# A change to a kernel

A Trainium2 kernel in raw Bass. Each change is traced through the code before it is run; then its result is given, and at the end why.

## The inputs

From the reference program:

~~~python
D_MODEL = 1024
BATCH = 1
SEQ = 512
DEPTH = 2
CHUNK = 64
EPS = 1e-6
GLA_HEADS = 4
GLA_DK = 64
GLA_DV = 128
GLA_GATE_RANK = 16
GLA_GATE_TAU = 16.0
GLA_QK = GLA_HEADS * GLA_DK
GLA_V = GLA_HEADS * GLA_DV
GDN_HEADS = 4
GDN_DK = 128
GDN_DV = 128
GDN_CONV = 4
GDN_QK = GDN_HEADS * GDN_DK
GDN_V = GDN_HEADS * GDN_DV
GDN_QKV = 2 * GDN_QK + GDN_V
AB_SPLITS = [GLA_QK, GLA_QK, GLA_V, GLA_GATE_RANK, GLA_V, GDN_QKV, GDN_HEADS, GDN_HEADS, GDN_V]
AB_IN = sum(AB_SPLITS)
AB_MIX = GLA_V + GDN_V
SWA_Q_HEADS = 16
SWA_KV_HEADS = 4
SWA_GROUP = SWA_Q_HEADS // SWA_KV_HEADS
SWA_HEAD_DIM = 64
WINDOW = 128
WIN_CHUNKS = WINDOW // CHUNK
ROPE_THETA = 10000.0
SWA_SPLITS = [SWA_Q_HEADS * SWA_HEAD_DIM, SWA_KV_HEADS * SWA_HEAD_DIM, SWA_KV_HEADS * SWA_HEAD_DIM]
SWA_IN = sum(SWA_SPLITS)
SWA_OUT = SWA_Q_HEADS * SWA_HEAD_DIM
N_EXPERTS = 16
N_GROUPS = 4
EXPERTS_PER_GROUP = N_EXPERTS // N_GROUPS
TOPK_GROUPS = 1
TOP_K = 2
D_EXPERT = 512
N_EVEN = (DEPTH + 1) // 2
~~~

The reference program's inputs, by name, type and shape:

~~~text
x: float32 [1, 512, 1024]
c: float32 [1, 1024]
positions: int32 [1, 512]
router_w: float32 [1024, 16]
router_bias: float32 [16]
ada_w: float32 [2, 1024, 6144]
ada_b: float32 [2, 6144]
norm_mix: float32 [2, 1024]
norm_ffn: float32 [2, 1024]
ab_w_in: float32 [1, 1024, 3608]
gla_gate_w2: float32 [1, 16, 256]
gla_gate_b: float32 [1, 256]
gla_norm: float32 [1, 128]
gdn_conv: float32 [1, 4, 1536]
gdn_a_log: float32 [1, 4]
gdn_dt_bias: float32 [1, 4]
gdn_norm: float32 [1, 128]
ab_w_out: float32 [1, 1024, 1024]
swa_w_in: float32 [1, 1024, 1536]
swa_q_norm: float32 [1, 64]
swa_k_norm: float32 [1, 64]
swa_sinks: float32 [1, 16]
swa_w_out: float32 [1, 1024, 1024]
moe_w_gate: float32 [2, 16, 1024, 512]
moe_w_up: float32 [2, 16, 1024, 512]
moe_w_down: float32 [2, 16, 512, 1024]
~~~

## The kernel

This version passes the check below. Parts that the changes do not touch are left out, as marked.

~~~python
import itertools
from contextlib import ExitStack
import concourse.bass as bass
import numpy as np
from concourse import mybir
P = 128
SEQ, D = 512, 1024
TT = SEQ // P
KD = D // P
CHUNK = 64
EPS = 1e-6
HEADS = 4
GLA_DK, DV = 64, 128
RANK = 16
QW, NQ, NKV, HD = 1024, 16, 4, 64
# ... lines 16 to 78 left out
class Steps:
    def __init__(self, sem, names, credit=0):
        self.sem, self.names, self.n, self.credit, self.k = sem, list(names), len(names), credit, 0
    def at(self, t, name):
        return (t + self.credit) * self.n + self.names.index(name) + 1
    def one(self, name):
        assert self.names[self.k % self.n] == name, (self.names[self.k % self.n], name)
        self.k += 1
        return 1
def build_block(nc, a, out):
    ctx = ExitStack()
    with ctx:
        def sem(name):
            return ctx.enter_context(nc.semaphore(name))
# ... lines 93 to 103 left out
        ring, x, hT, early_mod, const, par, work = (area[name] for name, _ in AREAS)
# ... lines 105 to 112 left out
        ps = ctx.enter_context(nc.psum_tensor("ps", [P, 8, 512], F32))
# ... lines 114 to 120 left out
        def carve(which, *shape, rounded=False):
            n = int(np.prod(shape))
            t = (area_r if rounded else area)[which]
            o = top[which]
            top[which] = o + n
            assert top[which] <= (NPAR if which == "par" else NWORK), (which, top[which])
            v = t[:, o:o + n]
            if len(shape) == 2:
                v = v.rearrange("p (a b) -> p a b", a=shape[0])
            elif len(shape) == 3:
                v = v.rearrange("p (a b c) -> p a b c", a=shape[0], b=shape[1])
            elif len(shape) == 4:
                v = v.rearrange("p (a b c d) -> p a b c d", a=shape[0], b=shape[1], c=shape[2])
            return v
        def bank(b, *shape):
            v = ps[:, b, :]
            if len(shape) == 2:
                v = v[:, 0:shape[0] * shape[1]].rearrange("p (a b) -> p a b", a=shape[0])
            elif len(shape) == 3:
                v = v[:, 0:shape[0] * shape[1] * shape[2]].rearrange("p (a b c) -> p a b c", a=shape[0], b=shape[1])
            return v
# ... lines 142 to 146 left out
        gdn_gain = carve("par", DV)
# ... lines 148 to 156 left out
        ss = carve("par", TT)
        var = carve("par", TT)
        rstd = carve("par", TT)
# ... lines 160 to 193 left out
        sums_in = [sem(f"sums_in{n}") for n in range(3)]
# ... lines 195 to 214 left out
        init_dve = sem("init_dve")
        GATE_PE = Steps(sem("gla_gate_pe"), ["gaT", "z", "cums"])
        GATE_ACT = Steps(sem("gla_gate_act"), ["abs", "e", "l", "eb", "enb", "ekb"])
        GATE_DVE = Steps(sem("gla_gate_dve"), ["gaT", "g", "zg"])
        GLP_PE = Steps(sem("gla_prep_pe"), ["qkT", "A", "u0", "u1"])
        GLP_DVE = Steps(sem("gla_prep_dve"), ["qd", "kz", "ku"])
        GLA_PE = Steps(sem("gla_pe"), ["o", "int0", "int1"])
        GLA_DVE = Steps(sem("gla_dve"), ["A", "s0", "s1"])
        GLN_PE = Steps(sem("gla_norm_pe"), ["oT"])
        GLN_ACT = Steps(sem("gla_norm_act"), ["ss0", "ss1", "ss2", "ss3", "root", "oT0", "oT1", "oT2", "oT3"])
        GLN_DVE = Steps(sem("gla_norm_dve"), ["var", "n1", "n2", "n3", "rstd", "on0", "on1", "on2", "on3"])
        PRE_DVE = Steps(sem("gdn_pre_dve"), ["u", "au", "mx", "g", "lnb", "lk", "lq", "lbk", "pre", "colj"])
        PRE_ACT = Steps(sem("gdn_pre_act"), ["e", "l", "expa", "lnss", "exp"])
        PRE_PE = Steps(sem("gdn_pre_pe"), ["cum"])
        tiles, levels = range(TT), range(1, 6)
        MAT_PE = Steps(sem("gdn_mat_pe"), [f"{n}{t}" for t in tiles for n in ("rows", "kk")] + [f"x0{t}" for t in tiles])
        MAT_ACT = Steps(sem("gdn_mat_act"), [f"{n}{t}" for n in ("exp", "x0") for t in tiles])
        MAT_DVE = Steps(sem("gdn_mat_dve"), [f"{n}{t}" for n in ("rep", "d", "at", "level0", "xt0", "level1") for t in tiles])
        INV_PE = Steps(sem("gdn_inv_pe"), [f"{n}{l}{t}" for l in levels for n in ("p", "y") for t in tiles])
        INV_ACT = Steps(sem("gdn_inv_act"), [f"p{l}{t}" for l in levels for t in tiles])
# ... lines 235 to 246 stand in the diff
        ROPE_DVE = Steps(sem("rope_dve"), ["pos", "ang", "k1", "k2", "r1", "r2", "r3", "r", "c1", "c2", "c3", "c"])
# ... lines 248 to 250 left out
        QK_DVE = Steps(sem("qk_dve"), ["ss", "var", "n1", "n2", "n3", "rstd", "a", "b", "c", "rope"])
# ... lines 252 to 254 left out
        SCO_ACT = Steps(sem("scores_act"), ["es", "exp"])
        VAL_PE = Steps(sem("values_pe"), ["t0"] + [x_ for n in range(1, 8) for x_ in (f"t{n}", f"v{n - 1}")] + ["v7", "oT"])
        VAL_DVE = Steps(sem("values_dve"), ["den", "rec", "o"])
        VAL_ACT = Steps(sem("values_act"), [f"t{n}" for n in range(8)] + ["oT"])
        RT_DVE = Steps(sem("router_dve"), ["e1", "sc", "sel", "psum", "pmax", "best", "other", "gs", "gmax", "geq", "gw",
                                           "gmw", "gdiff", "selm", "max1", "eq1", "w1", "mw1", "mk1", "selm2",
                                           "max2", "eq2", "w2", "mw2", "mk2", "own", "ownred", "wsum", "wrec", "wgt",
                                           "at", "pos", "l1", "l2", "l3", "place", "cols", "half", "spread", "far", "dest", "rows",
                                           "fl", "key", "top8", "nov", "ent", "enti", "ei", "ovl"])
        RT_PE = Steps(sem("router_pe"), ["logits", "pos", "tot", "tab"])
        RT_ACT = Steps(sem("router_act"), ["exp"])
# ... lines 266 to 323 left out
        def rows(w, n):
# ... lines 325 to 342 left out
        qd = carve("work", 2, 2, P)
        ku = carve("work", 2, 2, 256)
# ... lines 345 to 349 left out
        rep = carve("work", 2, HEADS, P)
        ex = carve("work", HEADS, P)
        xt = carve("work", TT, HEADS, P)
# ... lines 353 to 359 stand in the diff
        spare = ring[:, 2:4].rearrange("p s k f -> p (s k f)")
        at, lev_at, xx, pm = (spare[:, 2048 * n:2048 * n + 2048].rearrange("p (t a b) -> p t a b", t=TT, a=HEADS) for n in range(4))
        prep = spare[:, 0:6144].rearrange("p (n s a b) -> p n s a b", n=6, s=2, a=HEADS)
        u_b, wt_b, qd_b, qkt = (prep[:, n] for n in range(4))
        ku_b = spare[:, 4096:6144].rearrange("p (s c a b) -> p s c a b", s=2, c=2, a=HEADS)
        top["work"] = max(gla_end, top["work"])
        pzb = carve("work", TT, 512)
# ... lines 367 to 371 left out
        g_b = carve("work", TT, HEADS)
# ... lines 373 to 376 left out
        lq = carve("work", TT, HEADS)
        lbk = carve("work", TT, HEADS)
        pre = carve("work", 5, TT, HEADS)
        pexp = carve("work", 5, TT, HEADS)
# ... lines 381 to 416 left out
        junk = mod[:, 1536:2048]
        res_tmp = mod[:, 0:512]
        oT = hT
# ... lines 420 to 423 left out
        sm = [carve("work", NQ, 256), pq.rearrange("p t (a b) -> p (t a) b", b=256)]
# ... lines 425 to 498 left out
        def quarter(i):
            c, w, at_ = split_chunks[i // 4]
            k = slice(2 * (i % 4), 2 * (i % 4) + 2)
            high = area_r["work"][:, at_ + D * (i % 3):at_ + D * (i % 3) + D].rearrange("p (k f) -> p k f", k=2)
            return ring[:, c % RING, k, 0:w], high[:, :, 0:w], area_r["ring"][:, c % RING, k, 0:w]
        def quarter_used(i):
            chunk, q = i // 4, i % 4
            if q < 3:
# ... lines 507 to 512 stand in the diff
        AB_COLS = [0, C_GA, 512, C_QKVB, C_QKVB + 512, C_QKVB + 1024, C_ZA, C_ZB]
        AB_KIND = ["qk", "small", "v", "f0", "f1", "f2", "za", "zb"]
        jobs = [(n, t, AB_KIND[n]) for n in range(8) for t in range(TT)]
        emptied, counts = [], {"s": 0, "v": 0}
        for j, (n, t, kind) in enumerate(jobs):
# ... lines 518 to 523 left out
        for j, _ in enumerate(swa_jobs):
# ... lines 525 to 528 left out
        def emptier(j):
            e, k = emptied[j]
            st = proj_act if e == "s" else proj_dve
            return st.sem, st.at(k, "ev")
# ... lines 533 to 535 left out
        def rotations(multiply, t, which):
            for n in which:
                for xh, at_ in head_parts(t):
                    src = xh[:, :, 0:32] if n in (0, 3) else xh[:, :, 32:64]
# ... lines 540 to 650 left out
            sp.wait_ge(COL_PE.sem, COL_PE.at(0, "cols"))
# ... lines 652 to 689 left out
                pool.wait_ge(RT_DVE.sem, RT_DVE.at(l, "rows"))
# ... lines 691 to 768 left out
        def _(pe):
            mm = nc.tensor.matmul
            def turn(dst, src, k=P):
                return nc.tensor.transpose(dst, src, ident[0:k, 0:k])
# ... lines 773 to 779 left out
                pe.wait_ge(FIRST_DVE.sem, FIRST_DVE.at(0, "rep"))
# ... lines 781 to 790 left out
            def mod_sums(l, lo, hi):
                S, banks = MOD_PE[l], MOD_BANKS[l]
                for r in range(lo, hi):
                    if r >= len(banks):
                        pe.wait_ge(MOD_ACT[l].sem, MOD_ACT[l].at(0, f"r{r - len(banks)}"))
                    mm(bank(banks[r % len(banks)]), cst("ones"), mod[:, 2048 + 512 * r:2048 + 512 * r + 512], start=True, stop=True
                       ).then_inc(S.sem, S.one(f"r{r}"))
# ... lines 798 to 801 left out
                ins.then_inc(COL_PE.sem, COL_PE.one("cols"))
# ... lines 803 to 832 left out
                    ins.then_inc(conv_pe.sem, conv_pe.one("ss"))
# ... lines 834 to 893 left out
                pe.wait_ge(GLP_DVE.sem, GLP_DVE.at(t, "ku"))
# ... lines 895 to 901 left out
            def gla():
# ... lines 903 to 906 left out
                for t in range(TT):
# ... lines 908 to 910 left out
                    for hd in range(HEADS):
                        ins = mm(bank(t)[:, cols(hd)], at_g[:, hd], pv[:, t, cols(hd)], start=(hd == 0), stop=False,
                                 skip_group_check=True)
                    ins.then_inc(GLA_PE.sem, GLA_PE.one("o"))
                    for c in range(2):
# ... lines 916 to 918 left out
                            pe.wait_ge(GLA_DVE.sem, GLA_DVE.at(t, "s0"))
                        r = slice(CHUNK * c, CHUNK * c + CHUNK)
                        for f in range(2):
                            ins = mm(bank(t)[r, 256 * f:256 * f + 256], qd[:, t % 2, f, r], st_g[:, f], start=False, stop=(f == 1),
                                     skip_group_check=True)
# ... lines 924 to 930 left out
                    ins.then_inc(GLN_PE.sem, GLN_PE.one("oT"))
# ... lines 932 to 939 left out
            def gdn_inverses():
# ... lines 941 to 949 left out
                for t in range(TT):
                    pe.wait_ge(MAT_DVE.sem, MAT_DVE.at(0, f"xt0{t}"))
                    for hd in range(HEADS):
                        ins = turn(bank(t)[:, cols(hd)], xt[:, t, hd])
                    ins.then_inc(MAT_PE.sem, MAT_PE.one(f"x0{t}"))
                for l in range(1, 6):
# ... lines 956 to 964 left out
                    for t in range(TT):
                        pe.wait_ge(INV_ACT.sem, INV_ACT.at(0, f"p{l}{t}"))
                        for hd in range(HEADS):
                            ins = mm(bank(4 + t)[:, cols(hd)], pm[:, t, hd], xt[:, t, hd], start=True, stop=True)
                        if l < 5:
                            for hd in range(HEADS):
# ... lines 971 to 991 stand in the diff
                ins.then_inc(GDP_PE.sem, GDP_PE.one("kv"))
# ... lines 993 to 1036 stand in the diff
                if t >= 2:
                    pe.wait_ge(TN_ACT_EV.sem, TN_ACT_EV.at(u - 2, "ev"))
                    pe.wait_ge(TN_DVE_EV.sem, TN_DVE_EV.at(u - 2, "ev"))
                for half, name in enumerate(("lo", "hi")):
                    for k in range(4):
                        kk = 4 * half + k
                        ins = turn(bank(4 + 2 * (t % 2) + half)[:, cols(k)], h[:, t, kk * P:kk * P + P])
# ... lines 1044 to 1114 left out
            def values(t):
# ... lines 1116 to 1119 left out
                        pe.wait_ge(VAL_ACT.sem, VAL_ACT.at(t - 1, "oT"))
# ... lines 1121 to 1124 left out
                pe.wait_ge(SCO_ACT.sem, SCO_ACT.at(t, "exp"))
# ... lines 1126 to 1128 left out
                for n in range(8):
# ... lines 1130 to 1132 left out
                    for hh in range(2):
                        hd = 2 * n + hh
                        o = bank(6 + hd // 8)[:, HD * (hd % 8):HD * (hd % 8) + HD]
                        kv = slice(256 + HD * (n // 2), 256 + HD * (n // 2) + HD)
# ... lines 1137 to 1146 left out
                ins.then_inc(VAL_PE.sem, VAL_PE.one("oT"))
# ... lines 1148 to 1161 left out
            def router(l):
                def ranks(n):
                    ids = mk12[:, n].rearrange("p t e -> p (t e)")
                    mm(bank(2)[:, 0:64], cst("before"), ids, start=(n == 0), stop=False, skip_group_check=True)
                    for u in range(1, TT):
                        ins = mm(bank(2)[:, NE * u:64], cst("ones"), ids[:, 0:64 - NE * u], start=False, stop=(n == 1 and u == TT - 1),
                                 skip_group_check=True)
# ... lines 1169 to 1289 left out
            nc.tensor.drain().then_inc(phase_done, 1)
# ... lines 1291 to 1304 stand in the diff
            nc.tensor.drain().then_inc(phase_done, 1)
# ... lines 1306 to 1323 left out
        def _(act):
            def f(out, in_, fn=ACT.Copy, **kw):
                return nc.scalar.activation(out, in_, fn, **kw)
            tables = itertools.count()
            def table(fn):
                n = next(tables)
                r = slice(32 * (n // TT), 32 * (n // TT) + 1)
                f(table_out[r, n % TT:n % TT + 1], cst("ones", 0, 1)[r], fn)
# ... lines 1332 to 1348 left out
                act.wait_ge(norm_dve.sem, norm_dve.at(0, "var"))
# ... lines 1350 to 1354 left out
                act.wait_ge(RN_DVE.sem, RN_DVE.at(t, "var"))
                f(rstd[:, c], var[:, c], ACT.Abs_reciprocal_sqrt).then_inc(RN_ACT.sem, RN_ACT.one("rs"))
            def row_norm(t):
                act.wait_ge(RN_DVE.sem, RN_DVE.at(t, "rstd"))
# ... lines 1359 to 1365 left out
            def put_mod(l, lo, hi):
                S, banks = MOD_ACT[l], MOD_BANKS[l]
                for r in range(lo, hi):
                    act.wait_ge(MOD_PE[l].sem, MOD_PE[l].at(0, f"r{r}"))
                    f(mod[:, 2048 + 512 * r:2048 + 512 * r + 512], bank(banks[r % len(banks)])).then_inc(S.sem, S.one(f"r{r}"))
# ... lines 1371 to 1400 left out
                    f(junk_wide, x[:, t], ACT.Square, accum_out=ss[:, t:t + 1]).then_inc(TN_ACT.sem, TN_ACT.one("ss"))
                    if t == TT - 1:
                        put_away(t - 1)
                    act.wait_ge(TN_DVE.sem, TN_DVE.at(u, "var"))
# ... lines 1405 to 1410 left out
            def project_ab():
# ... lines 1412 to 1419 left out
                        act.wait_ge(conv_pe.sem, conv_pe.at(ct - 2, "ss"))
                    f(conv_sq[:, ct % 2], qkvT[:, ct, 3:3 + SEQ], ACT.Square).then_inc(conv_act.sem, conv_act.one("sq"))
                for n in range(8):
                    for q in range(4):
                        if 4 * n + q + 2 < 32:
                            high_part(q0 + 4 * n + q + 2)
                        if q == 3:
                            for t in range(TT):
                                j, kind = 4 * n + t, AB_KIND[n]
                                if emptied[j][0] == "s":
                                    act.wait_ge(proj_pe.sem, proj_pe.at(j, "job"))
                                    src = bank(t)
# ... lines 1432 to 1447 left out
            def gla():
# ... lines 1449 to 1457 left out
                f(enb_all, ps[:, 4:8, 0:256], ACT.Exp, scale=-1.0 / 16).then_inc(GATE_ACT.sem, GATE_ACT.one("enb"))
                f(ekb_all, ps[:, 4:8, 256:512], ACT.Exp, scale=1.0 / 16).then_inc(GATE_ACT.sem, GATE_ACT.one("ekb"))
                table(ACT.Abs_reciprocal_sqrt)
                for t in range(TT):
                    act.wait_ge(GLA_PE.sem, GLA_PE.at(t, "int1"))
                    for hd in range(HEADS):
                        ins = f(gla_sq[:, t, cols(hd)], bank(t)[:, cols(hd)], ACT.Square,
                                accum_out=sm_g[:, 0, HEADS * t + hd:HEADS * t + hd + 1])
                    ins.then_inc(GLN_ACT.sem, GLN_ACT.one(f"ss{t}"))
                act.wait_ge(GLN_DVE.sem, GLN_DVE.at(0, "var"))
                f(sm_g[:, 2], sm_g[:, 1], ACT.Abs_reciprocal_sqrt).then_inc(GLN_ACT.sem, GLN_ACT.one("root"))
                for t in range(TT):
                    act.wait_ge(GLN_PE.sem, GLN_PE.at(t, "oT"))
                    f(oT[:, 0:HEADS, cols(t)], bank(4 + t, HEADS, P)).then_inc(GLN_ACT.sem, GLN_ACT.one(f"oT{t}"))
            def gdn_pre():
                act.wait_ge(PRE_DVE.sem, PRE_DVE.at(0, "au"))
                f(pre_l, pre_a, ACT.Exp, scale=-1.0).then_inc(PRE_ACT.sem, PRE_ACT.one("e"))
                act.wait_ge(PRE_ACT.sem, PRE_ACT.at(0, "e"))
                f(pre_l, pre_l, ACT.Ln, bias=1.0).then_inc(PRE_ACT.sem, PRE_ACT.one("l"))
                f(nexpa, a_log, ACT.Exp).then_inc(PRE_ACT.sem, PRE_ACT.one("expa"))
# ... lines 1478 to 1483 stand in the diff
                    f(pm[:, t], pm[:, t], ACT.Exp).then_inc(MAT_ACT.sem, MAT_ACT.one(f"exp{t}"))
# ... lines 1485 to 1487 left out
                for l in range(1, 6):
                    for t in range(TT):
                        act.wait_ge(INV_PE.sem, INV_PE.at(0, f"p{l}{t}"))
# ... lines 1491 to 1525 stand in the diff
                    if t == 0:
# ... lines 1527 to 1535 left out
            def qk_stats(t):
                if t:
                    act.wait_ge(QK_DVE.sem, QK_DVE.at(t - 1, "ss"))
                for n in range(3):
                    act.wait_ge(*emptier(NJ + 3 * t + n))
                f(sq2[:, 0:QW], pq[:, t], ACT.Square)
                f(sq2[:, QW:1280], pkv[:, t, 0:256], ACT.Square).then_inc(QK_ACT.sem, QK_ACT.one("sq"))
                act.wait_ge(QK_DVE.sem, QK_DVE.at(t, "var"))
                f(qk_s[:, 2, t], qk_s[:, 1, t], ACT.Abs_reciprocal_sqrt).then_inc(QK_ACT.sem, QK_ACT.one("root"))
            def put_q(t):
# ... lines 1546 to 1550 left out
                for par_ in range(2):
                    src = bank(6, 2, 2, P)[64 * par_:64 * par_ + 64, 0]
# ... lines 1553 to 1562 left out
                ins.then_inc(SCO_ACT.sem, SCO_ACT.one("exp"))
# ... lines 1564 to 1579 left out
                    act.wait_ge(VAL_PE.sem, VAL_PE.at(t, "oT"))
                    f(oT[:, :, cols(t)], ps[:, 4:6].rearrange("p b (k n) -> p (b k) n", k=4)).then_inc(VAL_ACT.sem, VAL_ACT.one("oT"))
# ... lines 1582 to 1606 left out
                f(r_e, bank(LOGIT_BANK, TT, NE), ACT.Exp, scale=-1.0).then_inc(RT_ACT.sem, RT_ACT.one("exp"))
# ... lines 1608 to 1665 left out
            f(junk_wide[:, 0:KD], cond, ACT.Exp, scale=-1.0).then_inc(cond_act.sem, cond_act.one("exp"))
# ... lines 1667 to 1674 left out
            act.wait_ge(phase_done, 3 * 2)
            gdn_pre()
# ... lines 1677 to 1687 stand in the diff
            nc.scalar.drain().then_inc(phase_done, 1)
# ... lines 1689 to 1692 left out
            table(ACT.Abs_reciprocal_sqrt)
# ... lines 1694 to 1712 left out
        def _(dve):
            v = nc.vector
            def newton(st, r, y, vr, t1, last="rstd"):
                v.tensor_tensor(t1, y, y, ALU.mult).then_inc(st.sem, st.one("n1"))
                dve.wait_ge(st.sem, st.at(r, "n1"))
                v.tensor_tensor(t1, t1, vr, ALU.mult).then_inc(st.sem, st.one("n2"))
                dve.wait_ge(st.sem, st.at(r, "n2"))
                v.tensor_scalar(t1, t1, -0.5, 1.5, ALU.mult, ALU.add).then_inc(st.sem, st.one("n3"))
                dve.wait_ge(st.sem, st.at(r, "n3"))
                v.tensor_tensor(y, y, t1, ALU.mult).then_inc(st.sem, st.one(last))
                dve.wait_ge(st.sem, st.at(r, last))
# ... lines 1724 to 1748 left out
                dve.wait_ge(cond_act.sem, cond_act.at(0, "exp"))
# ... lines 1750 to 1756 left out
                v.tensor_copy(cond_rep, cond[:, 4:8].unsqueeze(2).to_broadcast([P, 4, P])).then_inc(S.sem, S.one("rep"))
# ... lines 1758 to 1780 left out
                v.tensor_scalar(var[:], ss[:], 1.0 / D, EPS, ALU.mult, ALU.add).then_inc(norm_dve.sem, norm_dve.one("var"))
                dve.wait_ge(norm_dve.sem, norm_dve.at(0, "var"))
# ... lines 1783 to 1801 left out
                dve.wait_ge(COL_PE.sem, COL_PE.at(0, "cols"))
# ... lines 1803 to 1809 left out
                v.tensor_scalar(var[:, c], ss[:, c], 1.0 / D, EPS, ALU.mult, ALU.add).then_inc(RN_DVE.sem, RN_DVE.one("var"))
                dve.wait_ge(RN_DVE.sem, RN_DVE.at(t, "var"))
                dve.wait_ge(RN_ACT.sem, RN_ACT.at(t, "rs"))
# ... lines 1813 to 1819 left out
            def project_ab():
# ... lines 1821 to 1837 left out
                for n in range(8):
                    for q in range(4):
# ... lines 1840 to 1843 left out
                        if q == 3:
                            for t in range(TT):
                                j, kind = 4 * n + t, AB_KIND[n]
                                if emptied[j][0] == "v":
                                    dve.wait_ge(proj_pe.sem, proj_pe.at(j, "job"))
                                    src = bank(t)
                                    dst = {"qk": pqk[:, t], "v": pv[:, t]}.get(kind)
                                    if kind == "small":
                                        dst, src = psm[:, t], src[:, 0:24]
# ... lines 1853 to 1857 left out
                dve.wait_ge(conv_pe.sem, conv_pe.at(7, "ss"))
# ... lines 1859 to 1869 left out
                ins.then_inc(GATE_DVE.sem, GATE_DVE.one("zg"))
# ... lines 1871 to 1877 left out
                                       op0=ALU.mult, op1=ALU.mult).then_inc(GLP_DVE.sem, GLP_DVE.one("qd"))
# ... lines 1879 to 1886 left out
                ins.then_inc(GLP_DVE.sem, GLP_DVE.one("ku"))
            def gla():
# ... lines 1889 to 1892 left out
                for t in range(TT):
# ... lines 1894 to 1897 left out
                    for c in range(2):
                        dve.wait_ge(GLA_PE.sem, GLA_PE.at(t, f"int{c}"))
                        for hd in range(HEADS):
                            f, r = hd // 2, slice(64 * (hd % 2), 64 * (hd % 2) + 64)
# ... lines 1902 to 1911 left out
                v.tensor_scalar(sm_g[:, 1], sm_g[:, 0], 1.0 / DV, EPS, ALU.mult, ALU.add).then_inc(GLN_DVE.sem, GLN_DVE.one("var"))
                dve.wait_ge(GLN_ACT.sem, GLN_ACT.at(0, "root"))
                dve.wait_ge(GLN_DVE.sem, GLN_DVE.at(0, "var"))
                newton(GLN_DVE, 0, sm_g[:, 2], sm_g[:, 1], sm_g[:, 3])
                for t in range(TT):
                    for hd in range(HEADS):
                        n = HEADS * t + hd
# ... lines 1919 to 1934 stand in the diff
                v.tensor_copy(pre_u[:, :, 4:8], psm[:, :, 20:24]).then_inc(D_.sem, D_.one("u"))
# ... lines 1936 to 1942 left out
                v.scalar_tensor_tensor(out=g_b, in0=pre_a[:, :, 0:4], scalar=-1.0,
                                               in1=nexpa.unsqueeze(1).to_broadcast([P, TT, HEADS]), op0=ALU.mult, op1=ALU.mult).then_inc(D_.sem, D_.one("g"))
# ... lines 1945 to 1948 left out
                v.tensor_scalar(lq, ssk[:, :, 0:4], -0.5, float(-0.5 * np.log(DV)), ALU.mult, ALU.add).then_inc(D_.sem, D_.one("lq"))
                dve.wait_ge(D_.sem, D_.at(0, "lq"))
# ... lines 1951 to 1960 left out
                dve.wait_ge(PRE_ACT.sem, PRE_ACT.at(0, "exp"))
            def level(l):
                return cst("lev", P * l, P).unsqueeze(1).to_broadcast([P, HEADS, P])
            def gdn_inverses():
# ... lines 1965 to 1980 left out
                for t in range(TT):
                    dve.wait_ge(MAT_DVE.sem, MAT_DVE.at(0, f"level0{t}"))
                    v.tensor_tensor(xt[:, t], ident.unsqueeze(1).to_broadcast([P, HEADS, P]), lev_at[:, t], ALU.subtract
# ... lines 1984 to 1988 left out
                for l in range(1, 6):
                    for t in range(TT):
# ... lines 1991 to 1993 left out
                        v.tensor_tensor(xt[:, t], xt[:, t], bank(4 + t, HEADS, P), ALU.subtract).then_inc(INV_DVE.sem, INV_DVE.one(f"xt{l}{t}"))
                        if l < 5:
                            v.tensor_tensor(xx[:, t], xx[:, t], bank(t, HEADS, P), ALU.subtract).then_inc(INV_DVE.sem, INV_DVE.one(f"x{l}{t}"))
                            v.tensor_tensor(lev_at[:, t], at[:, t], level(l + 1), ALU.mult).then_inc(INV_DVE.sem, INV_DVE.one(f"level{l}{t}"))
# ... lines 1998 to 2004 stand in the diff
                                                 in1=cst("incl_bias"), op0=ALU.add, op1=ALU.add)
                ins.then_inc(S.sem, S.one("d"))
# ... lines 2007 to 2019 stand in the diff
                ins.then_inc(S.sem, S.one("ku"))
            def by_token(n, t, r=slice(0, P)):
# ... lines 2022 to 2066 stand in the diff
                c = slice(t, t + 1)
                dve.wait_ge(TN_ACT.sem, TN_ACT.at(u, "ss"))
                v.tensor_scalar(var[:, c], ss[:, c], 1.0 / D, EPS, ALU.mult, ALU.add).then_inc(TN_DVE.sem, TN_DVE.one("var"))
                dve.wait_ge(TN_DVE.sem, TN_DVE.at(u, "var"))
                dve.wait_ge(TN_ACT.sem, TN_ACT.at(u, "root"))
                newton(TN_DVE, u, rstd[:, c], var[:, c], nt1[:, c])
                v.scalar_tensor_tensor(out=hx_tmp, in0=x[:, t], scalar=rstd[:, c], in1=scale,
# ... lines 2074 to 2164 left out
                v.tensor_reduce(qk_s[:, 0, t], sq2.rearrange("p (a b) -> p a b", a=20), AX.X, ALU.add).then_inc(Q.sem, Q.one("ss"))
                dve.wait_ge(Q.sem, Q.at(t, "ss"))
                v.tensor_scalar(qk_s[:, 1, t], qk_s[:, 0, t], 1.0 / HD, EPS, ALU.mult, ALU.add).then_inc(Q.sem, Q.one("var"))
                dve.wait_ge(Q.sem, Q.at(t, "var"))
# ... lines 2169 to 2216 left out
                    dve.wait_ge(SCO_ACT.sem, SCO_ACT.at(t, "exp"))
# ... lines 2218 to 2223 left out
                        dve.wait_ge(VAL_PE.sem, VAL_PE.at(t - 1, "oT"))
# ... lines 2225 to 2249 left out
                dve.wait_ge(RT_ACT.sem, RT_ACT.at(l, "exp"))
# ... lines 2251 to 2298 left out
                pick(0, bank(2)[:, 0:64]).then_inc(R.sem, R.one("at"))
                dve.wait_ge(R.sem, R.at(l, "at"))
# ... lines 2301 to 2312 left out
                                at_col.unsqueeze(2).to_broadcast([P, 8, 64]), ALU.is_equal).then_inc(R.sem, R.one("cols"))
# ... lines 2314 to 2316 left out
                dve.wait_ge(R.sem, R.at(l, "cols"))
# ... lines 2318 to 2327 left out
                v.tensor_scalar(row_i[:], dest_i[:], 1, None, ALU.logical_shift_right).then_inc(R.sem, R.one("rows"))
# ... lines 2329 to 2445 left out
            for z_ in (kz, ku, at_g):
                v.memset(z_, 0.0)
            v.memset(st_g, 0.0).then_inc(init_dve, 1)
            dve.wait_ge(init_dve, 2)
            gla()
# ... lines 2451 to 2470 stand in the diff
            v.drain().then_inc(phase_done, 1)
            experts(0)
# ... lines 2473 to 2516 left out
~~~

## The check

Each version is built for the chip and then run in the instruction-level simulator with its race detector on. The run must end, and the outputs must be finite and agree with the reference within bounds. A version can fail by a data race, a semaphore race, a deadlock, NaN or inf, wrong values, a read of memory that it has not written, or a refusal by the build. The simulator fills memory that was never written with NaN and refuses most reads of bytes that still belong to an earlier tile.

## Change 1, to the kernel above

~~~diff
--- before.py
+++ after.py
@@ -235,12 +235,13 @@
         INV_DVE = Steps(sem("gdn_inv_dve"), [f"{n}{l}{t}" for l in levels for t in tiles
                                              for n in (("xt", "x", "level") if l < 5 else ("xt", ))])
         GDP_PE = Steps(sem("gdn_prep_pe"), ["rows", "kq", "kv", "uw"])
-        GDP_ACT = Steps(sem("gdn_prep_act"), ["exp", "eq", "wT"])
-        GDP_DVE = Steps(sem("gdn_prep_dve"), ["rep", "d", "qk", "qd", "ku", "kb", "vb", "u"])
-        GDN_DVE = Steps(sem("gdn_dve"), ["vn0", "s0", "vn1", "s1", "zg", "var", "n1", "n2", "n3", "rstd", "on"])
+        GDP_ACT = Steps(sem("gdn_prep_act"), ["rep", "exp", "eq", "wT", "u"])
+        GDP_DVE = Steps(sem("gdn_prep_dve"), ["kb", "vb", "d", "qk", "qd", "ku"])
+        GDN_DVE = Steps(sem("gdn_dve"), ["vn0", "s0", "vn1", "s1"])
+        GDH_DVE = Steps(sem("gdn_norm_dve"), ["zg", "var", "n1", "n2", "n3", "rstd", "on"])
         GDN_ACT = Steps(sem("gdn_act"), ["ss", "rs"])
         GDO_ACT = Steps(sem("gdn_out_act"), ["oT"])
-        GDN_PE = Steps(sem("gdn_pe"), ["ws0", "o0", "up0", "ws1", "o1", "up1"])
+        GDN_PE = Steps(sem("gdn_pe"), ["ws0", "up0", "ws1", "up1", "o"])
         GDO_PE = Steps(sem("gdn_out_pe"), ["oT"])
         outp_pe = Steps(sem("outp_pe"), ["job"])
         outp_dve = Steps(sem("outp_dve"), ["tmp", "x"])
@@ -353,7 +354,7 @@
         kb_b = carve("work", HEADS, P)
         vb_b = carve("work", HEADS, P)
         vn = carve("work", HEADS, P)
-        st_b = carve("work", HEADS, P)
+        st_b = carve("work", 3, HEADS, P)
         zg_b = carve("work", HEADS, P)
         on_b = carve("work", HEADS, P)
         sm_b = carve("work", 5, HEADS)
@@ -507,6 +508,7 @@
                 return Q_PE.sem, Q_PE.at(3 * chunk + q, "used")
             return proj_pe.sem, proj_pe.at(4 * chunk + 3, "job")
         LOGIT_BANK = 3
+        O_BANKS = (0, 5)
         GATE_BANK, UP_BANK, TURN_BANK, Y_BANK, X_BANK = 3, 0, 1, 4, 6
         def cols(t):
             return slice(P * t, P * t + P)
@@ -971,21 +973,22 @@
                                 ins = mm(bank(t)[:, cols(hd)], xt[:, t, hd], pm[:, t, hd], start=True, stop=True)
                         ins.then_inc(INV_PE.sem, INV_PE.one(f"y{l}{t}"))
                 pe.wait_ge(INV_DVE.sem, INV_DVE.at(0, f"xt5{TT - 1}"))
-            def gdn_prep(t):
-                pe.wait_ge(GDP_DVE.sem, GDP_DVE.at(t, "rep"))
-                if t:
-                    pe.wait_ge(GDP_ACT.sem, GDP_ACT.at(t - 1, "eq"))
+            def gdn_rows(t):
+                pe.wait_ge(GDP_ACT.sem, GDP_ACT.at(t, "rep"))
                 for hd in range(HEADS):
                     mm(bank(1)[:, cols(hd)], rep[:, 0, hd], cst("tri"), start=True, stop=False)
                     ins = mm(bank(1)[:, cols(hd)], rep[:, 1, hd], ident, start=False, stop=True)
                 ins.then_inc(GDP_PE.sem, GDP_PE.one("rows"))
+            def gdn_kq(t):
                 if t:
-                    pe.wait_ge(GDP_DVE.sem, GDP_DVE.at(t - 1, "u"))
+                    pe.wait_ge(GDP_DVE.sem, GDP_DVE.at(t - 1, "qk"))
                 for hd in range(HEADS):
                     ins = mm(bank(3)[:, cols(hd)], qkvT[:, 4 + hd, tok(t)], qkvT[:, hd, tok(t)], start=True, stop=True)
                 ins.then_inc(GDP_PE.sem, GDP_PE.one("kq"))
+            def gdn_kv(t):
                 if t:
-                    pe.wait_ge(GDP_ACT.sem, GDP_ACT.at(t - 1, "wT"))
+                    pe.wait_ge(GDP_DVE.sem, GDP_DVE.at(t - 1, "ku"))
+                    pe.wait_ge(GDP_ACT.sem, GDP_ACT.at(t - 1, "u"))
                 for b, f in ((6, 4), (7, 8)):
                     for hd in range(HEADS):
                         ins = turn(bank(b)[:, cols(hd)], qkvT[:, f + hd, tok(t)])
@@ -993,44 +996,59 @@
             def gdn_solve(t):
                 pe.wait_ge(GDP_DVE.sem, GDP_DVE.at(t, "vb"))
                 for hd in range(HEADS):
-                    mm(bank(3)[:, cols(hd)], xt[:, t, hd], vb_b[:, hd], start=True, stop=True)
+                    mm(bank(2)[:, cols(hd)], kb_b[:, hd], xt[:, t, hd], start=True, stop=True)
                 for hd in range(HEADS):
-                    ins = mm(bank(6)[:, cols(hd)], kb_b[:, hd], xt[:, t, hd], start=True, stop=True)
+                    ins = mm(bank(7)[:, cols(hd)], xt[:, t, hd], vb_b[:, hd], start=True, stop=True)
                 ins.then_inc(GDP_PE.sem, GDP_PE.one("uw"))
             def turn_output_b(t):
-                pe.wait_ge(GDN_DVE.sem, GDN_DVE.at(t, "on"))
-                if t:
-                    pe.wait_ge(GDO_ACT.sem, GDO_ACT.at(t - 1, "oT"))
+                pe.wait_ge(GDH_DVE.sem, GDH_DVE.at(t, "on"))
                 for hd in range(HEADS):
-                    ins = turn(bank(2)[:, cols(hd)], on_b[:, hd])
+                    ins = turn(bank(O_BANKS[t % 2])[:, cols(hd)], on_b[:, hd])
                 ins.then_inc(GDO_PE.sem, GDO_PE.one("oT"))
+            def gdn_out(t):
+                if t >= 2:
+                    pe.wait_ge(GDO_ACT.sem, GDO_ACT.at(t - 2, "oT"))
+                o, b = bank(O_BANKS[t % 2]), t % 2
+                for hd in range(HEADS):
+                    mm(o[:, cols(hd)], qkt[:, b, hd], vn[:, hd], start=(hd == 0), stop=False, skip_group_check=True)
+                for c in range(2):
+                    r = slice(CHUNK * c, CHUNK * c + CHUNK)
+                    for hd in range(HEADS):
+                        ins = mm(o[r, cols(hd)], qd_b[:, b, hd, r], st_b[:, (2 * t + c) % 3, hd], start=False, stop=True, skip_group_check=True)
+                ins.then_inc(GDN_PE.sem, GDN_PE.one("o"))
             def gdn(t):
-                b = t % 2
-                if t + 1 < TT:
-                    gdn_prep(t + 1)
-                if t:
-                    turn_output_b(t - 1)
+                b, ahead = t % 2, t + 1 < TT
                 pe.wait_ge(GDP_ACT.sem, GDP_ACT.at(t, "wT"))
-                if t:
-                    pe.wait_ge(GDN_DVE.sem, GDN_DVE.at(t - 1, "on"))
-                    pe.wait_ge(GDN_ACT.sem, GDN_ACT.at(t - 1, "ss"))
                 for c in range(2):
                     r = slice(CHUNK * c, CHUNK * c + CHUNK)
                     if c:
                         pe.wait_ge(GDN_DVE.sem, GDN_DVE.at(t, "s0"))
+                    elif t:
+                        pe.wait_ge(GDN_DVE.sem, GDN_DVE.at(t - 1, "s1"))
                     for hd in range(HEADS):
-                        ins = mm(bank(4)[r, cols(hd)], wt_b[:, b, hd, r], st_b[:, hd], start=True, stop=True)
+                        ins = mm(bank(4)[r, cols(hd)], wt_b[:, b, hd, r], st_b[:, (2 * t + c) % 3, hd], start=True, stop=True)
                     ins.then_inc(GDN_PE.sem, GDN_PE.one(f"ws{c}"))
+                    if c == 0 and ahead:
+                        gdn_rows(t + 1)
+                    if c == 1 and ahead:
+                        gdn_kv(t + 1)
+                    if not ahead:
+                        if c == 0:
+                            pe.wait_ge(sums_in[0], 16)
+                        mod_sums(0, 2 * c, 2 * c + 2)
+                    if c == 1 and t:
+                        turn_output_b(t - 1)
                     pe.wait_ge(GDN_DVE.sem, GDN_DVE.at(t, f"vn{c}"))
+                    if c == 0:
+                        pe.wait_ge(GDP_DVE.sem, GDP_DVE.at(t, "ku"))
                     for hd in range(HEADS):
-                        mm(bank(0)[r, cols(hd)], qd_b[:, b, hd, r], st_b[:, hd], start=True, stop=False)
-                        ins = mm(bank(0)[r, cols(hd)], qkt[:, b, hd, r], vn[:, hd], start=False, stop=True)
-                    ins.then_inc(GDN_PE.sem, GDN_PE.one(f"o{c}"))
-                    for hd in range(HEADS):
-                        ins = mm(bank(5)[:, cols(hd)], ku_b[:, b, c, hd], vn[:, hd], start=True, stop=True)
+                        ins = mm(bank(4)[:, cols(hd)], ku_b[:, b, c, hd], vn[:, hd], start=True, stop=True)
                     ins.then_inc(GDN_PE.sem, GDN_PE.one(f"up{c}"))
-                if t + 1 < TT:
+                    if c == 0 and ahead:
+                        gdn_kq(t + 1)
+                if ahead:
                     gdn_solve(t + 1)
+                gdn_out(t)
             def turn_tile(l, t):
                 u = TT * l + t
                 pe.wait_ge(TN_DVE.sem, TN_DVE.at(u, "h"))
@@ -1291,14 +1309,14 @@
             pe.wait_ge(phase_done, 3 * 2)
             gdn_pre()
             gdn_inverses()
-            gdn_prep(0)
+            gdn_rows(0)
+            gdn_kq(0)
+            gdn_kv(0)
             gdn_solve(0)
             for t in range(TT):
                 gdn(t)
-            pe.wait_ge(sums_in[0], 16)
-            mod_sums(0, 0, 4)
+            mod_sums(0, 4, 8)
             turn_output_b(TT - 1)
-            mod_sums(0, 4, 8)
             nc.tensor.drain().then_inc(phase_done, 1)
             pe.wait_ge(phase_done, 3 * 3)
             project_out(0)
@@ -1478,6 +1496,7 @@
                 f(ssk, ssk, ACT.Ln).then_inc(PRE_ACT.sem, PRE_ACT.one("lnss"))
                 act.wait_ge(PRE_DVE.sem, PRE_DVE.at(0, "pre"))
                 f(pexp, pre, ACT.Exp).then_inc(PRE_ACT.sem, PRE_ACT.one("exp"))
+                gdn_rep(0)
             def gdn_inverses():
                 for t in range(TT):
                     act.wait_ge(MAT_DVE.sem, MAT_DVE.at(0, f"d{t}"))
@@ -1491,35 +1510,52 @@
                         if l > 1:
                             act.wait_ge(INV_PE.sem, INV_PE.at(0, f"y{l - 1}{t}"))
                         f(pm[:, t], bank(t, HEADS, P)).then_inc(INV_ACT.sem, INV_ACT.one(f"p{l}{t}"))
+            def gdn_rep(t):
+                if t:
+                    act.wait_ge(GDP_PE.sem, GDP_PE.at(t - 1, "rows"))
+                else:
+                    act.wait_ge(PRE_DVE.sem, PRE_DVE.at(0, "lq"))
+                for n, src in enumerate((g_b, lq)):
+                    ins = f(rep[:, n], src[:, t].unsqueeze(2).to_broadcast([P, HEADS, P]))
+                ins.then_inc(GDP_ACT.sem, GDP_ACT.one("rep"))
             def gdn_prep(t):
                 b = t % 2
                 act.wait_ge(GDP_DVE.sem, GDP_DVE.at(t, "d"))
                 f(ex, ex, ACT.Exp).then_inc(GDP_ACT.sem, GDP_ACT.one("exp"))
                 if t >= 2:
-                    act.wait_ge(GDN_PE.sem, GDN_PE.at(t - 2, "up1"))
+                    act.wait_ge(GDN_PE.sem, GDN_PE.at(t - 2, "o"))
                 f(qd_b[:, b], bank(1, HEADS, P), ACT.Exp).then_inc(GDP_ACT.sem, GDP_ACT.one("eq"))
             def gdn_solve(t):
                 act.wait_ge(GDP_PE.sem, GDP_PE.at(t, "uw"))
-                f(wt_b[:, t % 2], bank(6, HEADS, P)).then_inc(GDP_ACT.sem, GDP_ACT.one("wT"))
+                f(wt_b[:, t % 2], bank(2, HEADS, P)).then_inc(GDP_ACT.sem, GDP_ACT.one("wT"))
+                f(u_b[:, t % 2], bank(7, HEADS, P)).then_inc(GDP_ACT.sem, GDP_ACT.one("u"))
             def put_output_b(t):
                 act.wait_ge(GDO_PE.sem, GDO_PE.at(t, "oT"))
-                f(oT[:, HEADS:2 * HEADS, cols(t)], bank(2, HEADS, P)).then_inc(GDO_ACT.sem, GDO_ACT.one("oT"))
+                f(oT[:, HEADS:2 * HEADS, cols(t)], bank(O_BANKS[t % 2], HEADS, P)).then_inc(GDO_ACT.sem, GDO_ACT.one("oT"))
+            def gdn_root(t):
+                act.wait_ge(GDN_PE.sem, GDN_PE.at(t, "o"))
+                for hd in range(HEADS):
+                    ins = f(junk[:, cols(hd)], bank(O_BANKS[t % 2])[:, cols(hd)], ACT.Square, accum_out=sm_b[:, 0, hd:hd + 1])
+                ins.then_inc(GDN_ACT.sem, GDN_ACT.one("ss"))
+                act.wait_ge(GDH_DVE.sem, GDH_DVE.at(t, "var"))
+                f(sm_b[:, 2], sm_b[:, 1], ACT.Abs_reciprocal_sqrt).then_inc(GDN_ACT.sem, GDN_ACT.one("rs"))
             def gdn(t):
-                if t + 1 < TT:
+                ahead = t + 1 < TT
+                if t:
+                    gdn_root(t - 1)
+                if ahead:
+                    table(ACT.Exp)
                     gdn_prep(t + 1)
+                else:
+                    put_mod(0, 0, 4)
                 if t:
                     put_output_b(t - 1)
-                if t + 1 < TT:
+                if ahead:
                     gdn_solve(t + 1)
-                table(ACT.Abs_reciprocal_sqrt)
-                act.wait_ge(GDN_PE.sem, GDN_PE.at(t, "o1"))
-                for hd in range(HEADS):
-                    ins = f(junk[:, cols(hd)], bank(0)[:, cols(hd)], ACT.Square, accum_out=sm_b[:, 0, hd:hd + 1])
-                ins.then_inc(GDN_ACT.sem, GDN_ACT.one("ss"))
-                act.wait_ge(GDN_DVE.sem, GDN_DVE.at(t, "var"))
-                f(sm_b[:, 2], sm_b[:, 1], ACT.Abs_reciprocal_sqrt).then_inc(GDN_ACT.sem, GDN_ACT.one("rs"))
-                if t + 1 < TT:
-                    table(ACT.Exp)
+                if t + 2 < TT:
+                    gdn_rep(t + 2)
+                if ahead:
+                    table(ACT.Abs_reciprocal_sqrt)
             def project_swa():
                 for jj, (n, t) in enumerate(swa_jobs):
                     j = NJ + jj
@@ -1677,11 +1713,12 @@
             gdn_inverses()
             gdn_prep(0)
             gdn_solve(0)
+            gdn_rep(1)
             for t in range(TT):
                 gdn(t)
-            put_mod(0, 0, 4)
+            gdn_root(TT - 1)
+            put_mod(0, 4, 8)
             put_output_b(TT - 1)
-            put_mod(0, 4, 8)
             act.drain().then_inc(phase_done, 1)
             act.wait_ge(phase_done, 3 * 3)
             norm_tiles(0)
@@ -1919,16 +1956,6 @@
                         ins = v.scalar_tensor_tensor(out=on_g[:, t, hd], in0=bank(t)[:, cols(hd)], scalar=sm_g[:, 2, n:n + 1],
                                                      in1=on_g[:, t, hd], op0=ALU.mult, op1=ALU.mult)
                     ins.then_inc(GLN_DVE.sem, GLN_DVE.one(f"on{t}"))
-            def head_norm(st, st_act, t, sm, o, zg, on, exp_name):
-                dve.wait_ge(st_act.sem, st_act.at(t, "ss"))
-                v.tensor_scalar(sm[:, 1], sm[:, 0], 1.0 / DV, EPS, ALU.mult, ALU.add).then_inc(st.sem, st.one("var"))
-                dve.wait_ge(st_act.sem, st_act.at(t, exp_name))
-                dve.wait_ge(st.sem, st.at(t, "var"))
-                newton(st, t, sm[:, 2], sm[:, 1], sm[:, 3])
-                for hd in range(HEADS):
-                    ins = v.scalar_tensor_tensor(out=on[:, hd], in0=o[:, cols(hd)], scalar=sm[:, 2, hd:hd + 1],
-                                                 in1=zg[:, hd], op0=ALU.mult, op1=ALU.mult)
-                ins.then_inc(st.sem, st.one("on"))
             def gdn_pre():
                 D_ = PRE_DVE
                 v.tensor_tensor(pre_u[:, :, 0:4], psm[:, :, 16:20], dt_bias.unsqueeze(1).to_broadcast([P, TT, HEADS]), ALU.add)
@@ -1998,7 +2025,7 @@
                     if l < 5:
                         mix_sides(1)
             def gdn_prep_decays(t):
-                S, b = GDP_DVE, t % 2
+                S = GDP_DVE
                 dve.wait_ge(GDP_PE.sem, GDP_PE.at(t, "rows"))
                 for hd in range(HEADS):
                     ins = v.scalar_tensor_tensor(out=ex[:, hd], in0=bank(1)[:, cols(hd)], scalar=colj[:, t, hd:hd + 1],
@@ -2007,13 +2034,12 @@
             def gdn_prep_products(t):
                 S, b = GDP_DVE, t % 2
                 if t >= 2:
-                    dve.wait_ge(GDN_PE.sem, GDN_PE.at(t - 2, "up1"))
+                    dve.wait_ge(GDN_PE.sem, GDN_PE.at(t - 2, "o"))
                 dve.wait_ge(GDP_PE.sem, GDP_PE.at(t, "kq"))
                 dve.wait_ge(GDP_ACT.sem, GDP_ACT.at(t, "exp"))
                 v.tensor_tensor(qkt[:, b], bank(3, HEADS, P), ex, ALU.mult).then_inc(S.sem, S.one("qk"))
                 dve.wait_ge(GDP_ACT.sem, GDP_ACT.at(t, "eq"))
                 v.tensor_tensor(qd_b[:, b], qkvT[:, 0:4, 3 + P * t:3 + P * t + P], qd_b[:, b], ALU.mult).then_inc(S.sem, S.one("qd"))
-                dve.wait_ge(GDP_PE.sem, GDP_PE.at(t, "kv"))
                 for c in range(2):
                     r = slice(CHUNK * c, CHUNK * c + CHUNK)
                     ins = v.tensor_tensor(ku_b[r, b, c], bank(6, HEADS, P)[r], by_token(2, t, r), ALU.mult)
@@ -2022,45 +2048,52 @@
                 return pexp[r, n, t].unsqueeze(2).to_broadcast([r.stop - r.start, HEADS, P])
             def gdn_prep_solve(t):
                 S = GDP_DVE
+                dve.wait_ge(GDP_PE.sem, GDP_PE.at(t, "kv"))
+                if t:
+                    dve.wait_ge(GDP_PE.sem, GDP_PE.at(t - 1, "uw"))
                 v.tensor_tensor(kb_b, bank(6, HEADS, P), by_token(1, t), ALU.mult).then_inc(S.sem, S.one("kb"))
                 v.tensor_tensor(vb_b, bank(7, HEADS, P), by_token(0, t), ALU.mult).then_inc(S.sem, S.one("vb"))
-            def gdn_rep(t):
-                for n, src in enumerate((g_b, lq)):
-                    ins = v.tensor_copy(rep[:, n], src[:, t].unsqueeze(2).to_broadcast([P, HEADS, P]))
-                ins.then_inc(GDP_DVE.sem, GDP_DVE.one("rep"))
-            def gdn_u(t):
-                dve.wait_ge(GDP_PE.sem, GDP_PE.at(t, "uw"))
-                v.tensor_copy(u_b[:, t % 2], bank(3, HEADS, P)).then_inc(GDP_DVE.sem, GDP_DVE.one("u"))
+            def head_gate(t):
+                v.tensor_tensor(zg_b, pzb[:, t].rearrange("p (a b) -> p a b", a=HEADS),
+                                gdn_gain.unsqueeze(1).to_broadcast([P, HEADS, P]), ALU.mult).then_inc(GDH_DVE.sem, GDH_DVE.one("zg"))
+            def head_variance(t):
+                dve.wait_ge(GDN_ACT.sem, GDN_ACT.at(t, "ss"))
+                v.tensor_scalar(sm_b[:, 1], sm_b[:, 0], 1.0 / DV, EPS, ALU.mult, ALU.add).then_inc(GDH_DVE.sem, GDH_DVE.one("var"))
+            def head_norm(t):
+                S = GDH_DVE
+                dve.wait_ge(S.sem, S.at(t, "var"))
+                dve.wait_ge(GDN_ACT.sem, GDN_ACT.at(t, "rs"))
+                newton(S, t, sm_b[:, 2], sm_b[:, 1], sm_b[:, 3])
+                if t:
+                    dve.wait_ge(GDO_PE.sem, GDO_PE.at(t - 1, "oT"))
+                for hd in range(HEADS):
+                    ins = v.scalar_tensor_tensor(out=on_b[:, hd], in0=bank(O_BANKS[t % 2])[:, cols(hd)], scalar=sm_b[:, 2, hd:hd + 1],
+                                                 in1=zg_b[:, hd], op0=ALU.mult, op1=ALU.mult)
+                ins.then_inc(S.sem, S.one("on"))
             def gdn(t):
                 S, b, ahead = GDN_DVE, t % 2, t + 1 < TT
-                dve.wait_ge(GDP_DVE.sem, GDP_DVE.at(t, "u"))
+                dve.wait_ge(GDP_ACT.sem, GDP_ACT.at(t, "u"))
                 for c in range(2):
                     r = slice(CHUNK * c, CHUNK * c + CHUNK)
+                    k = 2 * t + c
                     dve.wait_ge(GDN_PE.sem, GDN_PE.at(t, f"ws{c}"))
                     v.tensor_tensor(vn[r], u_b[r, b], bank(4, HEADS, P)[r], ALU.subtract).then_inc(S.sem, S.one(f"vn{c}"))
-                    if ahead:
-                        if c == 0:
-                            gdn_prep_decays(t + 1)
-                        else:
-                            gdn_prep_solve(t + 1)
+                    if c == 0 and t:
+                        head_variance(t - 1)
+                    if c == 1 and ahead:
+                        gdn_prep_solve(t + 1)
+                        gdn_prep_decays(t + 1)
                     dve.wait_ge(GDN_PE.sem, GDN_PE.at(t, f"up{c}"))
                     for hd in range(HEADS):
-                        ins = v.scalar_tensor_tensor(out=st_b[:, hd], in0=st_b[:, hd], scalar=pexp[:, 3 + c, t, hd:hd + 1],
-                                                     in1=bank(5)[:, cols(hd)], op0=ALU.mult, op1=ALU.add)
+                        ins = v.scalar_tensor_tensor(out=st_b[:, (k + 1) % 3, hd], in0=st_b[:, k % 3, hd], scalar=pexp[:, 3 + c, t, hd:hd + 1],
+                                                     in1=bank(4)[:, cols(hd)], op0=ALU.mult, op1=ALU.add)
                     ins.then_inc(S.sem, S.one(f"s{c}"))
+                    if c == 0 and t:
+                        head_norm(t - 1)
                     dve.wait_ge(S.sem, S.at(t, f"s{c}"))
-                    if ahead and c == 0:
-                        gdn_prep_products(t + 1)
                 if ahead:
-                    gdn_u(t + 1)
-                if t + 2 < TT:
-                    gdn_rep(t + 2)
-                v.tensor_tensor(zg_b, pzb[:, t].rearrange("p (a b) -> p a b", a=HEADS),
-                                gdn_gain.unsqueeze(1).to_broadcast([P, HEADS, P]), ALU.mult).then_inc(S.sem, S.one("zg"))
-                dve.wait_ge(S.sem, S.at(t, "zg"))
-                if t:
-                    dve.wait_ge(GDO_PE.sem, GDO_PE.at(t - 1, "oT"))
-                head_norm(S, GDN_ACT, t, sm_b, bank(0), zg_b, on_b, "rs")
+                    gdn_prep_products(t + 1)
+                head_gate(t)
             def norm_tile(l, t):
                 u = TT * l + t
                 shift, scale = mod[:, 3 * D:4 * D], mod[:, 4 * D:5 * D]
@@ -2451,20 +2484,19 @@
             v.drain().then_inc(phase_done, 1)
             dve.wait_ge(phase_done, 3 * 2)
             v.memset(vn, 0.0)
-            v.memset(st_b, 0.0).then_inc(init_dve, 1)
+            v.memset(st_b[:, 0], 0.0).then_inc(init_dve, 1)
             dve.wait_ge(init_dve, 3)
             gdn_pre()
             gdn_inverses()
             v.memset(ku_b, 0.0).then_inc(init_dve, 1)
-            gdn_rep(0)
+            gdn_prep_solve(0)
             gdn_prep_decays(0)
             dve.wait_ge(init_dve, 4)
             gdn_prep_products(0)
-            gdn_prep_solve(0)
-            gdn_u(0)
-            gdn_rep(1)
             for t in range(TT):
                 gdn(t)
+            head_variance(TT - 1)
+            head_norm(TT - 1)
             v.drain().then_inc(phase_done, 1)
             dve.wait_ge(phase_done, 3 * 3)
             project_out(0)
~~~

### Trace

1. Diff, in order.
- Semaphores: GDP_ACT gains rep and u. GDP_DVE becomes kb, vb, d, qk, qd, ku. The norm steps move to GDH_DVE. GDN_PE becomes ws0, up0, ws1, up1, o.
- `st_b` grows to three slots. `O_BANKS = (0, 5)` is new.
- PE: prep is split into rows (bank 1), kq (bank 3) and kv (6, 7). Solve writes w to bank 2 and u to bank 7. ws and up share bank 4. The output product and its transpose share bank 0 or 5. `mod_sums` 0..3 move inside the last tile.
- ACT: writes `rep` and copies u; root and put_mod are reordered. The first rep sits at the end of `gdn_pre`.
- DVE: rep and u leave; head norm is split and trails one tile; prep is reordered; only slot 0 of `st_b` is zeroed.

2. Do the names match the emission order?
- DVE prologue: kb, vb, d, qk, qd, ku. In `gdn(t)`: prep_solve, decays, products, the same order.
- ACT: rep(0), exp, eq, wT, u, rep(1); then per tile exp, eq, wT, u, rep(t+2). This fits modulo five.
- GDN_PE: ws0, up0, ws1, up1, o.
- GDH: zg(0) ends tile 0; var, n1..on for 0 follow in tile 1, then zg(1).

All asserts hold.

3. State slots.
- t=0: ws0 reads slot 0, s0 writes 1, ws1 reads 1, s1 writes 2. `gdn_out(0)` reads 0 and 1.
- t=1: ws0 reads 2, s0 writes (2+1)%3 = 0. That overwrites a slot `gdn_out(0)` reads, but s0(1) waits up0(1), which PE issues after out(0), and matmuls complete in program order.
- t=3: k=6 and 7 use slots 0 and 1, and s1 writes 2.

Each slot is written before its read, slot 0 by `v.memset(st_b[:, 0], 0.0)`. `vn` is also safe: vn0(t+1) waits ws0(t+1), behind out(t).

4. Bank 4. ws0 is written, DVE reads it for vn0, and PE waits vn0 before up0. DVE reads up0 for s0, and PE waits s0 before ws1. vn1 and s1 repeat this, and ws0(t+1) waits `GDN_DVE.at(t - 1, "s1")`. Reuse is ordered.

5. Accumulation in the output bank. Only hd=0 has start, over all 128 partitions. By the Trainium skill's PSUM page this clears the bank's bits on all four quadrants. hd 1..3 find clear bits and overwrite; the chunk products then add. The transpose into that bank waits `on`, which follows DVE's reads and, through ss and var, ACT's squares. out(2) into bank 0 waits oT(0). Correct.

6. Banks 1, 2, 3, 6, 7 for tiles 1 to 3.
- rows(t+1) waits rep(t+1), which ACT issues after eq(t); d(t) precedes exp(t) there. Bank 1 is free.
- kq(t+1) waits qk(t). kv(t+1) waits ku(t) and u(t).
- uw(t+1) to bank 2 follows PE's wait on wT(t); to bank 7 it follows vb(t+1).

Ordered.

7. Deadlock at t=3? PE: ws0, sums 0 and 1, vn0, ku(3), up0, s0, ws1, sums 2 and 3, turn(2). ACT: root(2) needs o(2) and var(2), and DVE issues var(2) after vn0(3). ACT then does put_mod 0..3 and put_output_b(2). DVE's on(2) needs rs(2) and comes before s1(3). Even if a sum waits for an earlier put_mod, ACT reaches it after var(2), which needs vn0(3) and ACT's own ss(2). No cycle shows.

8. Which PSUM reads may be open when PE writes `mod_sums(0, 0, 2)` at t=3, c=0? PE has waited wT(3) and s1(2), then `sums_in[0]`. It waits vn0(3) and ku(3) only afterwards.
- Bank 3: DVE issues qk(3) in `gdn_prep_products(3)`, after s1(2). Neither wT(3) nor s1(2) covers that read.
- Bank 6: ku(3) likewise reads it after s1(2), uncovered.
- Bank 7: ACT issues the u(3) copy after wT(3), uncovered.
- Bank 4: holds ws0(3), which vn0(3) has still to read.
- Bank 0: holds o(2), still needed by root(2) and on(2).
- Bank 5: later written by out(3), which waits only oT(1), not the put_mod read.
- Banks 1 and 2: eq(3) and wT(3) are covered.

So the first two rounds need banks from {1, 2}. `MOD_BANKS` is defined in lines left out, and the diff does not alter it.

9. What does the passing code allow for that list? Its PE issued rounds 0..3 after up1(3), then `turn_output_b(3)` into bank 2.
- That turn waited on(3) and oT(2), not MOD_ACT. A sum in bank 2 could be overwritten before put_mod read it, and oT(2)'s read was not awaited before the sums. Bank 2 is excluded.
- Bank 0 still held o(3), unread. Bank 5 still held up1(3), with s1(3) unawaited.
- That leaves {1, 3, 4, 6, 7}.

Intersected with step 8, only bank 1 remains. Rounds 0 and 1 both fit only if the list holds one bank. The code `bank(banks[r % len(banks)])` with a wait at `r >= len(banks)` points to a rotation of several. With two or more distinct banks, round 0 or 1 lands in 3, 4, 6 or 7. For 3 or 6 it meets DVE's qk(3) or ku(3); for 7, ACT's u(3); for 4, DVE's vn0(3). The two sides have no ordering wait. The skill's PSUM page says such an overlap by bank and quadrant is a collision.

10. Could `sums_in[0]` supply the order? Its DMA's issue lines are left out. No printed line has that queue wait for qk(3), ku(3) or u(3), and the passing code needed no such wait.

11. Early `rep`. ACT now fills it at the end of `gdn_pre`, before `gdn_inverses`. DVE's inverse stage has its own `rep{t}` steps and PE `rows{t}` steps, whose lines are left out. If they write the same carve, gdn_rep(0)'s values collide with them, since ACT waits only `PRE_DVE.at(0, "lq")`. Both `g_b` and `lq` are written by then, so the sources are good. This remains a second possible race, not shown.

12. Engine legality. Broadcast activation copies, fp32 PSUM reads and one PSUM input per DVE op are all allowed. `st_b` adds 2*512 fp32 = 4096 bytes per partition; the total cannot be formed from printed lines.

13. Weighing. The recurrence, slots and accumulation hold. The riskiest access is the early mod sum at t=3, c=0: a write before the waits on ku(3) and vn0(3), into banks that the old order makes almost surely one of 3, 4, 6, 7. The forecast is a data race on PSUM, with doubt only over the unseen bank list.

Verdict before the run: it fails with a data race (chance of passing: 21 in 100).

### Result

The version failed with a data race.

~~~text
PsumBankConflict: PSUM bank conflict (core 0): PE WRITE(ps) and the earlier DVE READ(ps) both use PSUM bank 3, partitions 0-31, and nothing orders them: the earlier instruction is DVE instruction #483 and engine PE is only synchronized with DVE instructions through #482.
Prior Instruction I-10321 : DVE TensorTensor wait:S[gdn_prep_act]>=17 out=[dt.float32@ring_49_set+11776:[[16384, 128], [1, 512]]] in=[dt.float32@ps_set+1536:[[4096, 128], [1, 512]], dt.float32@work_61_set+1024:[[18540, 128], [1, 512]]] op=AluOpType.mult  update:S[gdn_prep_dve]++1
Current Instruction I-2957 :  PE Matmult out=[dt.float32@ps_set+1536:[[4096, 128], [1, 512]]] in=[dt.float32@early_mod_55_set+4096:[[7680, 128], [1, 512]], dt.float32@const_57_set+128:[[1064, 128], [1, 128]]] start_tensor_calc=True stop_tensor_calc=True tile_size=(128, 128) tile_position=(0, 0)  update:S[mod_pe0]++1
~~~

## Trying a fix

Step 8 found this fault: `gdn_prep_act>=17` is `GDP_ACT.at(3, "exp")`, so DVE #483 is qk(3) reading bank 3. PE, synchronized through #482, writes a `mod_pe0` round there. The early sums must first wait for ku(3), and for the uncovered u(3) copy.

~~~diff
--- before.py
+++ after.py
@@ -1036,4 +1036,6 @@
                         if c == 0:
                             pe.wait_ge(sums_in[0], 16)
+                            pe.wait_ge(GDP_DVE.sem, GDP_DVE.at(t, "ku"))
+                            pe.wait_ge(GDP_ACT.sem, GDP_ACT.at(t, "u"))
                         mod_sums(0, 2 * c, 2 * c + 2)
                     if c == 1 and t:
~~~

The ku(3) wait follows qk(3) in DVE order, covering banks 3 and 6; the u(3) wait covers bank 7. Both producers are issued without needing tile 3's sums or `up0`, so no cycle forms, and no count or space changes. The remaining risk is the unseen bank list: if it contains bank 4, the sums would still overwrite live recurrence results. A list clear of bank 4 is more likely, given the change's placement. Chance of passing: 85 in 100.

The patched version passed the check.

The pass confirms that ordering the early sums behind ku(3) and u(3) cures the fault; the patched version was not run on a chip. For bank 3 alone, a wait on qk(3) would do. "must first wait" is unproven for ku(3) and for u(3): whether those rounds use bank 6 or bank 7 rests on the left-out `MOD_BANKS`. Their overlap with both reads is given up. The sums could instead follow PE's vn0(3) wait.

## Why change 1 failed

The PSUM page and the message give the rule: accesses by two engines to one bank and quadrant must be ordered. Before the change PE had waited vn0(3), which DVE issued after qk(3) and ku(3). On a chip an overlap raises `PSUM_COLLISION` and colliding reads mostly return wrong data; an early sum would also overwrite the q·k product. Not run on a chip.

The trace in hindsight. The forecast was right. Step 8 decided it: it found that "Neither wT(3) nor s1(2) covers that read". Step 9 narrowed the unseen `MOD_BANKS` by elimination; that several banks rotate was a guess, and the message settles that bank 3 is in use. Step 10 rested on the left-out DMA lines, and the message confirms that no order came from there.

Step 11's possible `rep` overlap rested on left-out lines. The patched version keeps the same early `gdn_rep(0)`, and the simulator reported no race on it. Step 8's bank 4 case, vn0(3), is likewise not awaited before the sums in the patched version, and the check found no conflict there.

To carry over. When PSUM-writing matmuls are moved earlier into a pipelined loop, list for each target bank the last reads by the other engines and check that the waits PE has already done, at the new place, cover them. Here the wait on vn0(3) that formerly came first now comes after.
